# A change to a kernel

A Trainium2 kernel in Tile. Each change is traced through the code before it is run; then its result is given, and at the end why.

## The inputs

From the reference program:

~~~python
D_MODEL = 2048
BATCH = 1
SEQ = 256
DEPTH = 1
HEAD_DIM = 128
ATTN_HEADS = 8
ATTN_KV_HEADS = 2
ATTN_GROUP = ATTN_HEADS // ATTN_KV_HEADS
WINDOW = 128
ATTN_BLOCK = 128
N_BUCKETS = 32
MAX_DISTANCE = 128
DN_HEADS = 8
DN_KEY_DIM = 128
DN_VAL_DIM = 128
CONV_WIDTH = 5
DN_CHUNK = 64
MIX_WIDTH = ATTN_HEADS * HEAD_DIM + DN_HEADS * DN_VAL_DIM
PEER_HEADS = 8
PEER_NKEYS = 128
PEER_EXPERTS = PEER_NKEYS * PEER_NKEYS
PEER_QDIM = 256
PEER_HALF = PEER_QDIM // 2
PEER_TOPK = 16
PEER_BLOCK = 128
DEEPNORM_ALPHA = (2.0 * DEPTH) ** 0.25
DEEPNORM_BETA = (8.0 * DEPTH) ** -0.25
LN_EPS = 1e-5
RMS_EPS = 1e-6
SPLIT_SIZES = (ATTN_HEADS * HEAD_DIM, ATTN_KV_HEADS * HEAD_DIM, ATTN_KV_HEADS * HEAD_DIM,
               DN_HEADS * DN_KEY_DIM, DN_HEADS * DN_KEY_DIM, DN_HEADS * DN_VAL_DIM, DN_HEADS * DN_VAL_DIM,
               2 * DN_HEADS, 2 * DN_HEADS)
IN_WIDTH = int(sum(SPLIT_SIZES))
SPLIT_POINTS = tuple(int(c) for c in np.cumsum(SPLIT_SIZES)[:-1])
def setup_inputs(seed: int = 0) -> dict:
    key = jax.random.key(seed)
    ks = jax.random.split(key, 17)
    f32 = jnp.float32
    nrm = lambda k, shape, scale: jax.random.normal(k, shape, f32) * scale
    x = nrm(ks[0], (BATCH, SEQ, D_MODEL), 1.0)
    w_in = nrm(ks[1], (DEPTH, D_MODEL, IN_WIDTH), D_MODEL ** -0.5)
    conv_w = nrm(ks[2], (DEPTH, CONV_WIDTH, CONV_CH), CONV_WIDTH ** -0.5)
    a_log = jnp.log(jax.random.uniform(ks[3], (DEPTH, 2, DN_HEADS), f32, 1.0, 16.0))
    dt = jnp.exp(jax.random.uniform(ks[4], (DEPTH, 2, DN_HEADS), f32, math.log(1e-3), math.log(1e-1)))
    dt_bias = dt + jnp.log(-jnp.expm1(-dt))
    dn_norm_w = 1.0 + nrm(ks[5], (DEPTH, DN_VAL_DIM), 0.02)
    attn_sink = nrm(ks[6], (DEPTH, ATTN_HEADS), 0.5)
    rel_bias = nrm(ks[7], (N_BUCKETS, ATTN_HEADS), 0.5)
    w_out = nrm(ks[8], (DEPTH, MIX_WIDTH, D_MODEL), MIX_WIDTH ** -0.5 * DEEPNORM_BETA)
    ln1_g = 1.0 + nrm(ks[9], (DEPTH, D_MODEL), 0.02)
    ln1_b = nrm(ks[10], (DEPTH, D_MODEL), 0.02)
    peer_wq = nrm(ks[11], (DEPTH, D_MODEL, PEER_HEADS * PEER_QDIM), D_MODEL ** -0.5)
    peer_keys = nrm(ks[12], (DEPTH, 2, PEER_NKEYS, PEER_HALF), PEER_HALF ** -0.5)
    peer_u = nrm(ks[13], (DEPTH, PEER_EXPERTS, D_MODEL), D_MODEL ** -0.5)
    peer_v = nrm(ks[14], (DEPTH, PEER_EXPERTS, D_MODEL), DEEPNORM_BETA * PEER_HEADS ** -0.5)
    ln2_g = 1.0 + nrm(ks[15], (DEPTH, D_MODEL), 0.02)
    ln2_b = nrm(ks[16], (DEPTH, D_MODEL), 0.02)
    return {"x": x, "w_in": w_in, "conv_w": conv_w, "a_log": a_log, "dt_bias": dt_bias,
            "dn_norm_w": dn_norm_w, "attn_sink": attn_sink, "rel_bias": rel_bias, "w_out": w_out,
            "ln1_g": ln1_g, "ln1_b": ln1_b, "peer_wq": peer_wq, "peer_keys": peer_keys,
            "peer_u": peer_u, "peer_v": peer_v, "ln2_g": ln2_g, "ln2_b": ln2_b}
def setup_inputs(seed=0):
    import zlib
    import numpy as np
    out = dict(_drawn_inputs(seed))
    spreads = {}
    factors = {'dn_norm_w': 7.108, 'attn_sink': 41.436, 'ln2_g': 7.541, 'ln2_b': 7.966, 'rel_bias': 4.424}
    for name, (base, spread) in spreads.items():
        noise = np.random.default_rng([zlib.crc32(name.encode()), seed]).standard_normal(out[name].shape)
        drawn = base * np.exp(spread * noise) if base else spread * noise
        out[name] = __import__('jax').numpy.asarray(drawn.astype(out[name].dtype))
    for name, factor in factors.items():
        out[name] = (out[name] * factor).astype(out[name].dtype)
    return out
~~~

## The kernel

This version passes the check below. Parts that the changes do not touch are left out, as marked.

~~~python
from collections import deque
from contextlib import ExitStack
import numpy as np
import concourse.bass as bass
from concourse import mybir
F32 = mybir.dt.float32
F32R = mybir.dt.float32r
BF16 = mybir.dt.bfloat16
F16 = mybir.dt.float16
U32 = mybir.dt.uint32
I32 = mybir.dt.int32
AF = mybir.ActivationFunctionType
ALU = mybir.AluOpType
AX = mybir.AxisListType
PSUM = bass.MemoryType.PSUM
DRAM = bass.MemoryType.DRAM
P = 128
T = 256
TB = 2
D = 2048
KT = 16
AH = 8
KVH = 2
DH = 8
ALPHA = 2.0 ** 0.25
# ... lines 26 to 30 left out
NJ = 128
JH = 64
AHEAD = 200
ORDER = [0, 1, 4, 5, 2, 6, 7, 3]
LAST = {3: 0, 6: 4, 7: 7}
GROUP = 8
XP = [(0, 1), (1, 3), (4, 4), (8, 4), (12, 4)]
WAV = [(0, 1), (1, 3), (4, 3), (7, 3), (10, 3), (13, 3)]
WARM = 12
WARM1 = 10
UP = 2
DECAYS = {(1, 1): (2, 3), (2, 1): (3, 4), (3, 1): (4, 5), (3, 4): (5, 6), (4, 1): (6, 8)}
EXPS = {(2, 4): (2, 4), (4, 4): (4, 8)}
# ... lines 44 to 53 stand in the diff
    nc = tc.nc
    show = dbg or (lambda *_: None)
    ctx = ExitStack()
    with ctx:
        base = ctx.enter_context(tc.tile_pool(name="base", bufs=1))
        stm = ctx.enter_context(tc.tile_pool(name="stm", bufs=2))
        sml = ctx.enter_context(tc.tile_pool(name="sml", bufs=2))
        psum = ctx.enter_context(tc.tile_pool(name="psum", bufs=4, space=PSUM))
        dram = ctx.enter_context(tc.tile_pool(name="dram", bufs=1, space=DRAM))
        def gps():
            t = psum.tile([P, 512], F32, tag="g", name="gps", bufs=2)
            return t
        turn = [False, 0]
        def fps():
            turn[1] += turn[0]
            return (gps, sps)[turn[1] % 2]()
        def cps():
            t = psum.tile([P, 512], F32, tag="c", name="cps", bufs=4)
            return t
        def sps():
            t = psum.tile([P, 512], F32, tag="s", name="sps", bufs=2)
            return t
        def row(src):
            return bass.AP(tensor=src.tensor, offset=src.offset, ap=[[0, P], [1, D]])
        share = [128]
        depth = [stm, 4]
        def stream(src, w=512, into=None):
            n = src.shape[1]
            raw = stm.tile([P, 1024], F32, tag="raw", name="raw", bufs=3)
            nc.sync.dma_start(raw[:, :n], src)
            parts = []
            for c in range(0, n, w):
                if into:
                    hi, lo = (t[:, c // w] for t in into)
                else:
                    hi = depth[0].tile([P, 512], F32R, tag="hi", name="hi", bufs=depth[1])
                    lo = depth[0].tile([P, 512], F32R, tag="lo", name="lo", bufs=depth[1])
                m = w - share[0]
                with tc.high_priority(offset=AHEAD):
                    nc.scalar.activation(hi[:, :w], raw[:, c:c + w], AF.Copy)
                    nc.vector.tensor_sub(lo[:, :m], raw[:, c:c + m], hi[:, :m].bitcast(F32))
                    if m < w:
                        nc.gpsimd.tensor_sub(lo[:, m:w], raw[:, c + m:c + w], hi[:, m:w].bitcast(F32))
                parts.append((hi, lo))
            return parts
        def stationary(src):
            for half in range(2):
                parts = stream(src[half])
                for k in range(8):
                    hi, lo = parts[k // 4]
                    c = slice(k % 4 * P, k % 4 * P + P)
                    yield half * 8 + k, hi[:, c], lo[:, c]
        def block(src, m2):
            ps = fps()
            for kt, hi, lo in stationary(src):
                big = lambda s, e: nc.tensor.matmul(ps, hi, m2[:, kt].rearrange("p a t -> p (a t)"), start=s, stop=e)
                small = lambda: nc.tensor.matmul(ps[:, :T], lo, m2[:, kt, 0], start=False, stop=False)
# ... lines 111 to 117 left out
        def pieces(src, m2):
            ps = fps()
            for kt, hi, lo in stationary(src):
                for i, (w, s) in enumerate(((hi, 0), (hi, 1), (lo, 0))):
# ... lines 122 to 126 left out
        def narrow(src, m2):
            gen = pieces(src, m2)
            while True:
                try:
                    next(gen)
                except StopIteration as e:
                    return e.value
        def w_out_mms(acc, parts, p, first, last, tbs=(0, 1)):
            for c, (hi, lo) in enumerate(parts):
                for tb in tbs:
                    r = slice(tb * P, tb * P + P)
                    for j, (n, w) in enumerate(((0, hi), (0, lo), (1, hi))):
                        nc.tensor.matmul(acc[tb], mix2[:, p * 2 + c, n, r], w, start=first and c + j == 0,
                                         stop=last and c == 1 and j == 2)
        def w_out_quarter(q, acc):
            for p in ORDER:
                w_out_mms(acc, stream(a["w_out"][q, p]), p, p == ORDER[0], p == ORDER[-1])
                yield
        def gather(ps, out):
            tmp = uw.tile([P, T], F32, tag="tmp", name="tmp")
            nc.scalar.activation(tmp, ps[:, T:], AF.Copy)
            nc.vector.tensor_add(out, ps[:, :T], tmp)
        ident = base.tile([P, P], F32)
# ... lines 150 to 169 left out
        V = nc.vector
        G = nc.gpsimd
        with tc.tile_pool(name="mixp", bufs=1) as mixp:
            mix2 = mixp.tile([P, KT, 2, T], F32R)
            with tc.tile_pool(name="fc", bufs=1) as fc, tc.tile_pool(name="fw", bufs=2) as fw:
# ... lines 175 to 177 left out
                def load_x(k, n):
                    raw = big("xr").rearrange("p (k u) t -> p k (u t)", u=2)[:, :n]
# ... lines 180 to 194 left out
                for m, (k0, n) in enumerate(WAV):
                    if m < len(XP):
                        split_x(*xs[m])
                    parts = stream(a["w_av"][:, k0 * 288:(k0 + n) * 288], 288)
# ... lines 199 to 217 left out
                cut = np.cumsum([0, 16, 16, 2 * P, 120, 3 * P, 1, AH])
                part = [cst[:, i:j] for i, j in zip(cut[:-1], cut[1:])]
# ... lines 220 to 224 left out
                ones = fw.tile([P, P], F32, tag="c2", name="ones", bufs=5)
# ... lines 226 to 293 left out
                split = lambda x: x.rearrange("p (b t) -> p b t", b=TB)
# ... lines 295 to 358 left out
                def substitute(h0):
                    hs = slice(h0, h0 + GROUP)
                    n = GROUP * 16
                    rows = lambda t: t[:n].rearrange("p m i -> p (m i)")
# ... lines 363 to 382 left out
                def chain(h):
                    kq, rv, brk = kqs[:, h], rvs[:, h], brks[:, h]
                    lt = lm[:, h]
                    flat = lambda t: t.rearrange("p m i -> p (m i)")
                    quad = lambda t: t.rearrange("p (m i) -> p m i", m=4)
                    def flip(x):
                        pt = cps()
# ... lines 390 to 392 left out
                    def off(x, li):
                        pp = cps()
# ... lines 395 to 519 left out
                def attend(h, qa):
# ... lines 521 to 552 left out
                    pt = fw.tile([P, 2, T], F32, tag="pt", name="pt", bufs=1)
# ... lines 554 to 613 left out
                for h, n in enumerate((10, 6, 4, 3, 3, 2, 4)):
# ... lines 615 to 618 left out
                def pairs():
                    for h in range(0, DH, 2):
                        for _ in zip(chain(h), chain(h + 1)):
# ... lines 622 to 627 left out
                def attention():
                    qa = yield from query_block(0)
                    for h in range(AH):
                        gen = attend(h, qa)
                        next(gen)
                        yield
                        if h + 1 < AH:
                            qa = yield from query_block(h + 1)
                        for _ in gen:
                            yield
                for k, _ in enumerate(attention()):
# ... lines 639 to 641 left out
                    if k == 6 * AH - 4:
                        accs = [[gps(), gps()]]
                        first = w_out_quarter(0, accs[0])
                    if 6 * AH - 4 <= k < 6 * AH - 1:
                        pump(first, 2)
                for _ in chains:
                    pass
                pump(first, 8)
            show("mix2", mix2.bitcast(F32))
            with tc.tile_pool(name="lnp", bufs=1) as lnp:
                hx = lnp.tile([P, TB, D], F32)
# ... lines 653 to 656 left out
                accs += [[cps(), cps()], [cps(), cps()], [sps(), sps()]]
                st = [lnp.tile([P, 4, 6], F32, name=f"st{tb}") for tb in range(TB)]
                h2 = mpool.tile([P, KT, 2, T], F32R, tag="m2", name="h2")
                def drain(tb, q):
                    c = slice(q * 512, q * 512 + 512)
                    V.scalar_tensor_tensor(hx[:, tb, c], hx[:, tb, c], ALPHA, accs[q][tb], op0=ALU.mult, op1=ALU.add)
# ... lines 663 to 668 left out
                def norm1(tb):
                    if tb:
                        pw = sps()
# ... lines 672 to 674 left out
                    rs, nb, _ = scales(st[tb])
                    for q in range(4):
                        y = hx[:, tb, q * 512:q * 512 + 512]
                        nc.scalar.activation(y, y, AF.Identity, scale=rs, bias=nb)
                        pth = cps()
# ... lines 680 to 683 left out
                        for k in range(4):
                            kt = q * 4 + k
                            V.tensor_scalar(ht[:, k], pv4[:, k], gb1[:, 0, kt:kt + 1], gb1[:, 1, kt:kt + 1],
                                            op0=ALU.mult, op1=ALU.add)
# ... lines 688 to 691 left out
                for _ in w_out_quarter(1, accs[1]):
                    pass
                drains(0)
                held = {}
                for n, _ in enumerate(w_out_quarter(2, accs[2])):
                    if n >= 8 - HOLD:
                        held[ORDER[len(held)]] = hold(ORDER[len(held)])
                drains(1)
                for tb in range(TB):
                    for n, p in enumerate(ORDER):
                        if p not in held:
                            held[p] = hold(p)
                        w_out_mms(accs[3], held[p], p, n == 0, n == 7, (tb,))
                    if tb == 0:
                        drains(2)
                    drain(tb, 3)
                    norm1(tb)
# ... lines 709 to 722 stand in the diff
        jt = up.tile([P, T], F16)
        gp = up.tile([P, 2, T], F16)
        twin = up.tile([P, P, 2], F16)
# ... lines 726 to 736 stand in the diff
        uw = rctx.enter_context(tc.tile_pool(name="uwr", bufs=2))
# ... lines 738 to 743 stand in the diff
            qt = rt.tile([P, T], F32, tag="qt", name="qt", bufs=3)
            nc.scalar.activation(qt, narrow(a["wq"][h * 2 + part], h2), AF.Copy)
            return h, part, qt
        def score(h, part, qt):
            if part == 0:
                scs[h] = [cps(), None]
            pss = scs[h][0]
            for tb in range(TB):
                nc.tensor.matmul(pss[:, (tb * 2 + part) * P:(tb * 2 + part + 1) * P], qt[:, tb * P:tb * P + P],
                                 keys[:, part], start=True, stop=True)
            if part == 1:
                sc = rt.tile([P, TB, 2, P], F32, tag="sc", name="sc", bufs=8)
                nc.scalar.activation(sc.rearrange("p a b c -> p (a b c)"), pss, AF.Copy)
                scs[h][1] = sc
        def top16(src, val, idx, w):
            V.max(val[:, 0:8], src)
            V.max_index(idx[:, 0:8], val[:, 0:8], src)
            V.match_replace(w, val[:, 0:8], src, -3.0e38)
            V.max(val[:, 8:16], w)
            V.max_index(idx[:, 8:16], val[:, 8:16], w)
        def route(h):
            sc = scs[h][1]
            for tb in range(TB):
                sv = rt.tile([P, 2, 16], F32, tag="sv", name="sv")
                si = rt.tile([P, 2, 16], U32, tag="si", name="si")
                w = rt.tile([P, 256], F32, tag="w", name="w")
                for part in range(2):
                    top16(sc[:, tb, part], sv[:, part], si[:, part], w[:, :P])
                yield
                cd = rt.tile([P, 16, 16], F32, tag="cd", name="cd")
                V.tensor_add(cd, sv[:, 0, :, None].to_broadcast([P, 16, 16]),
                             sv[:, 1, None, :].to_broadcast([P, 16, 16]))
                ti = rt.tile([P, 3, 16], U32, tag="ti", name="ti")
                top16(cd.rearrange("p a b -> p (a b)"), rout[tb][2][:, h], ti[:, 0], w)
                V.tensor_single_scalar(ti[:, 1], ti[:, 0], 4, op=ALU.logical_shift_right)
                V.tensor_single_scalar(ti[:, 2], ti[:, 0], 15, op=ALU.bitwise_and)
                ab = rt.tile([P, 2, 16], F16, tag="ab", name="ab")
                V.tensor_copy(ab, ti[:, 1:3])
                sf = rt.tile([P, 2, 16], F16, tag="sf", name="sf")
                V.tensor_copy(sf, si)
                yield
                oh = rt.tile([P, 2, 16, 16], F16, tag="oh", name="oh")
                for part in range(2):
                    V.tensor_tensor(oh[:, part], ab[:, part, :, None].to_broadcast([P, 16, 16]), iota16,
                                    op=ALU.is_equal)
                    V.tensor_tensor(oh[:, part], oh[:, part], sf[:, part, None, :].to_broadcast([P, 16, 16]),
                                    op=ALU.mult)
                    V.tensor_reduce(rout[tb][part][:, h], oh[:, part], axis=AX.X, op=ALU.add)
                yield
        def gates(tb):
            gv = rout[tb][2]
            b8 = lambda x: x.to_broadcast([P, 8, 16])
            top = rt.tile([P, 8, 1], F32, tag="top", name="top")
            V.tensor_copy(top, gv[:, :, 0:1])
            V.tensor_tensor(gv, gv, b8(top), op=ALU.subtract)
            nc.scalar.activation(gv, gv, AF.Exp)
            sm = rt.tile([P, 8], F32, tag="sm", name="sm")
            V.tensor_reduce(sm, gv, axis=AX.X, op=ALU.add)
            V.reciprocal(sm, sm)
            V.tensor_tensor(gv, gv, b8(sm[:, :, None]), op=ALU.mult)
# ... lines 804 to 806 left out
            pr = cps()
            for n in range(3):
                nc.tensor.transpose(pr[:, n * P:n * P + P], rout[tb][n].rearrange("p h s -> p (h s)"), ident)
            r = slice(tb * P, tb * P + P)
# ... lines 811 to 814 left out
            V.scalar_tensor_tensor(gp[:, 1, r], pg, GATE, gp[:, 0, r], op0=ALU.mult, op1=ALU.subtract)
        pair = lambda x, n: x.rearrange("p (g u) -> p g u", u=2)[:, :, None, :].to_broadcast([P, 4, n, 2])
        def one_hot(x):
            t = uw.tile([P, 4, P, 2], F16, tag="oa", name="oa", bufs=1)
            V.tensor_tensor(t, twin[:, None].to_broadcast([P, 4, P, 2]), pair(x, P), op=ALU.is_equal)
            return t
        def spread(stage):
            j0 = JH if stage else 0
            for t0 in range(0, T, 8):
                pgm = cps()
                ts = slice(t0, t0 + 8)
                oa = one_hot(it[:, ts])
                gb = uw.tile([P, 3, 4, JH, 2], F16, tag="gb", name="gb")
                ob = gb[:, 2]
                V.tensor_tensor(ob, twin[:, None, j0:j0 + JH].to_broadcast([P, 4, JH, 2]), pair(jt[:, ts], JH),
                                op=ALU.is_equal)
                for n in range(2):
                    V.tensor_tensor(gb[:, n], ob, pair(gp[:, n, ts], JH), op=ALU.mult)
                for t in range(8):
                    for n in range(2):
# ... lines 835 to 841 stand in the diff
                else:
                    V.scalar_tensor_tensor(dst, pvw, 1 / GATE, dst, op0=ALU.mult, op1=ALU.mult)
                yield
        def u_block(j):
            if routing[0]:
                act = narrow(a["u"][j], h2)
            else:
# ... lines 849 to 953 stand in the diff
                with tc.high_priority(offset=AHEAD):
                    nc.scalar.activation(hi, raw[:, c0:c0 + m], AF.Copy)
                    V.tensor_sub(lo, raw[:, c0:c0 + m], hi.bitcast(F32))
# ... lines 957 to 997 stand in the diff
            for h in range(8):
                for part in range(2):
                    q = q_block(h, part)
                    if last:
                        score(*last)
                    last = q
                    yield
            for j in range(NJ):
                u_block(j)
                if j == 0:
                    score(*last)
# ... lines 1009 to 1014 left out
        next(work), next(work), next(work)
        depth[:] = deep, DEEP
        for h in range(8):
            for n, _ in enumerate(route(h)):
                if n != 3:
                    next(work)
        for tb in range(TB):
            gates(tb)
            next(work)
        rctx.close()
        routing[0] = False
        depth[:] = stm, 4
# ... lines 1027 to 1033 stand in the diff
            while n and extra:
                if next(extra[0], True):
                    extra.pop(0)
                else:
                    n -= 1
        for n, _ in enumerate(spread(1)):
# ... lines 1040 to 1091 stand in the diff
            for k in range(2):
                for n in range(2):
                    nc.sync.dma_start(tail[:, n], hnat_d[n * P:n * P + P]) if k == 0 else None
                    yield
                for n in range(2, 4):
                    nc.sync.dma_start(tail[:, n], row(a["ln2" if k else "ln1"][n - 2]))
                    yield
                if k == 0:
                    for n, op in ((2, ALU.mult), (3, ALU.add)):
                        for c in range(0, D, 1024):
                            nc.gpsimd.tensor_tensor(tail[:, 0:2, c:c + 1024], tail[:, 0:2, c:c + 1024],
                                                    tail[:, n:n + 1, c:c + 1024].to_broadcast([P, TB, 1024]), op=op)
                    for _ in range(16):
                        yield
        def finish_columns(tb, k, c0, c1, rs, nb, pool):
            y = tail[:, tb, c0:c1]
            g, b = tail[:, 2, c0:c1], tail[:, 3, c0:c1]
            if pool:
                nc.scalar.activation(y, y, AF.Identity, scale=rs, bias=nb[0])
                nc.gpsimd.tensor_tensor(y, y, g, op=ALU.mult)
                nc.gpsimd.tensor_tensor(y, y, b, op=ALU.add)
            else:
                V.scalar_tensor_tensor(y, y, nb[1], g, op0=ALU.subtract, op1=ALU.mult)
                V.scalar_tensor_tensor(y, y, rs, b, op0=ALU.mult, op1=ALU.add)
            (nc.scalar if k and pool else nc.sync).dma_start(a["out"][tb * P:tb * P + P, c0:c1], y)
        def combine(tb, scale):
            for n in range(4):
                y = tail[:, tb, n * 512:n * 512 + 512]
                if scale is not None:
                    V.scalar_tensor_tensor(y, y, scale, acc[tb][n], op0=ALU.mult, op1=ALU.add)
                yield V.bn_stats(st[tb][:, n], y)
        def finish_rows(tb, k, scale=ALPHA):
            for _ in combine(tb, scale):
                pass
            rs, nb, mu = scales(st[tb])
            for c0, c1, pool in CUTS[k]:
                finish_columns(tb, k, c0, c1, rs, (nb, mu), pool)
        over = up.tile([P, 1], I32, name="over")
# ... lines 1130 to 1136 stand in the diff
                for _ in load_tail():
                    pass
                for tb in range(TB):
                    y = tail[:, tb]
# ... lines 1141 to 1156 stand in the diff
                    for _ in combine(tb, None):
                        pass
# ... lines 1159 to 1174 stand in the diff
    i = np.arange(P)
    r, c = i[:, None], i[None, :]
    f = np.float32
    tri = np.stack([r <= c, r >= c], 1).astype(f)
    neg = np.where(tri > 0, f(0), f(NEG)).astype(f)
    lvl = np.stack([((r // (2 * b) == c // (2 * b)) & (r // b > c // b)).astype(f) for b in (32, 64)]
                   + [(r // 32 == c // 32).astype(f)], 1)
    return tri, neg, lvl
def _bucket():
    oh = np.zeros((33, 511), np.float32)
    for n in range(511):
# ... lines 1186 to 1189 left out
        else:
            k = d if d < 8 else min(15, 8 + sum(d >= t for t in (12, 16, 23, 32, 46, 64, 91)))
# ... lines 1192 to 1196 left out
def layout(inputs):
    import ml_dtypes
    i = {k: np.asarray(v) for k, v in inputs.items()}
    x = i["x"].reshape(T, D)
# ... lines 1201 to 1205 left out
    r = {
# ... lines 1207 to 1213 left out
        "ln1": np.stack([i["ln1_g"].reshape(D), i["ln1_b"].reshape(D)]),
# ... lines 1215 to 1217 left out
        "u": i["peer_u"][0].reshape(P, NJ, 2, KT // 2, P).transpose(1, 2, 4, 3, 0).reshape(NJ, 2, P, 1024),
        "v": i["peer_v"][0],
        "c_strict": np.triu(np.ones((P, P), np.float32), 1),
        "c_col": np.arange(1, P + 1, dtype=np.float32)[:, None],
        "ln2": np.stack([i["ln2_g"].reshape(D), i["ln2_b"].reshape(D)]),
# ... lines 1223 to 1229 left out
    return {k: np.ascontiguousarray(v) for k, v in r.items()}
def kernel(**inputs):
    import concourse.bacc as _bacc
    import concourse.tile as _tile
    from concourse.bass_utils import run_bass_kernel_spmd as _run
    arrays = layout(inputs)
    nc = _bacc.Bacc("TRN2", target_bir_lowering=False, num_devices=1)
    a = {k: nc.dram_tensor(k, v.shape, mybir.dt.from_np(v.dtype), kind="ExternalInput").ap()
         for k, v in arrays.items()}
    a["out"] = nc.dram_tensor("out", (T, D), F32, kind="ExternalOutput").ap()
# ... lines 1240 to 1242 left out
    return r.results[0]["out"].reshape(1, T, D)
~~~

## The check

Each version is built for the chip and then run in the instruction-level simulator with its race detector on. The run must end, and the outputs must be finite and agree with the reference within bounds. A version can fail by a data race, a semaphore race, a deadlock, NaN or inf, wrong values, a read of memory that it has not written, or a refusal by the build. The simulator fills memory that was never written with NaN and refuses most reads of bytes that still belong to an earlier tile. Tile gives a tile its slot at its first write; tiles of one tag take their slots in the order in which the code first writes them, while other ready work may be reordered; a deadlock over slots is found when the kernel is built. The race detector takes semaphore waits and drains, with what follows from them, as order. Queue order serves between TensorE's matmuls and transposes, except in the row-tile case below; on another engine it does not order a compute instruction's write after an earlier compute instruction's read, whatever the distance. It also counts as data races, when nothing orders them, two engines on one PSUM bank and 32-partition quadrant, reads included; two matmuls from different row tiles of one tiling mode into one bank and quadrant; and two Pool instructions in which different Q7 cores both read or both write the same 16 partitions, the cores being counted from each operand's start partition. A wait on an engine's compute instruction covers its earlier compute instructions. Most reads of SBUF or PSUM bytes last written under another tensor's name are refused, padding included.

## Change 1, to the kernel above

~~~diff
--- before.py
+++ after.py
@@ -44,10 +44,14 @@
 DEEP = 8
 LATE = 4
 HOLD = 4
-CAP = 40
 NL = JH * P
-READY = 27
-MIX = 29
+CB = 26
+CX = 14
+CT = CB + 2 * CX
+MIX = 45
+SWITCH = 6
+RAWS = 5
+LATE_X = 7
 CUTS = [[(0, 512, 0), (1024, 1536, 1), (512, 1024, 0), (1536, 2048, 1)],
         [(1664, 2048, 1), (0, 640, 0), (640, 1280, 0), (1280, 1664, 0)]]
 def build(tc, a, dbg=None):
@@ -709,14 +713,13 @@
         show("hnat", hnat_d)
         up = ctx.enter_context(tc.tile_pool(name="up", bufs=1))
         slots = []
-        cell = lambda h, j, tb: slots[1][:, tb, j] if h else slots[0][tb][:, j]
         strict = up.tile([P, P], F32)
         nc.gpsimd.dma_start(strict, a["c_strict"])
         one = up.tile([P, 2], F32)
         V.memset(one, 1.0)
-        totals = up.tile([P, 4], F32)
-        ids = [[[up.tile([P, CAP], U32, name=f"id{n}{h}{tb}") for n in "vw"] for tb in range(TB)] for h in range(2)]
-        rows_d = [[dram.tile([NL + 1, P], F32, name=f"rows{h}{tb}") for tb in range(TB)] for h in range(2)]
+        totals = up.tile([P, 2], F32)
+        ids = [[up.tile([P, CT], U32, name=f"id{n}{h}") for n in "vw"] for h in range(2)]
+        rows_d = [dram.tile([NL + 1, T], F32, name=f"rows{h}") for h in range(2)]
         iota = up.tile([P, P], F16)
         nc.gpsimd.dma_start(iota, a["c_iota"])
         it = up.tile([P, T], F16)
@@ -726,11 +729,6 @@
         V.tensor_copy(twin, iota[:, :, None].to_broadcast([P, P, 2]))
         col = up.tile([P, 1], F32)
         nc.gpsimd.dma_start(col, a["c_col"])
-        zero = up.tile([1, P], F32)
-        V.memset(zero, 0.0)
-        for h in range(2):
-            for tb in range(TB):
-                nc.gpsimd.dma_start(rows_d[h][tb][NL:NL + 1], zero)
         iota16 = iota[:, None, :16].to_broadcast([P, 16, 16])
         rctx = ExitStack()
         deep = rctx.enter_context(tc.tile_pool(name="deep", bufs=1))
@@ -738,6 +736,10 @@
         rt = rctx.enter_context(tc.tile_pool(name="rt", bufs=2))
         keys = rt.tile([P, 2, P], F32, tag="keys", name="keys", bufs=1)
         nc.gpsimd.dma_start(keys, a["keysT"])
+        zero = rt.tile([1, T], F32, tag="zero", name="zero", bufs=1)
+        V.memset(zero, 0.0)
+        for h in range(2):
+            nc.gpsimd.dma_start(rows_d[h][NL:NL + 1], zero)
         rout = [[rt.tile([P, 8, 16], F32, tag=f"r{n}{tb}", name="rout", bufs=1) for n in "ijg"] for tb in range(TB)]
         scs = {}
         def q_block(h, part):
@@ -835,7 +837,7 @@
                         nc.tensor.matmul(pgm[:, t * JH:t * JH + JH], oa[:, t // 2, :, t % 2],
                                          gb[:, n, t // 2, :, t % 2], start=n == 0, stop=n == 1)
                 c = slice(t0 % P, t0 % P + 8)
-                dst = slots[1][:, t0 // P, :, c] if stage else slots[0][t0 // P][:, :, c]
+                dst = slots[stage][:, :, t0 // P, c]
                 pvw = pgm.rearrange("p (t j) -> p j t", t=8)
                 if stage:
                     nc.scalar.activation(dst, pvw, AF.Copy, scale=1 / GATE)
@@ -849,105 +851,138 @@
                 act = uw.tile([P, T], F32, tag="act", name="act")
                 gather(block(a["u"][j], h2), act)
             if j < JH:
-                for tb in range(TB):
-                    nc.scalar.activation(cell(0, j, tb), act[:, tb * P:tb * P + P], AF.Gelu)
+                nc.scalar.activation(slots[0][:, j], act.rearrange("p (b t) -> p b t", b=TB), AF.Gelu)
             else:
-                nc.scalar.activation(act, act, AF.Gelu)
-                both = slots[1][:, :, j - JH]
-                (V if light[0] else nc.gpsimd).tensor_tensor(both, both, act.rearrange("p (b t) -> p b t", b=TB),
+                out = uw.tile([P, T], F32, tag="act", name="act") if routing[0] else act
+                nc.scalar.activation(out, act, AF.Gelu)
+                both = slots[1][:, j - JH]
+                (V if light[0] else nc.gpsimd).tensor_tensor(both, both, out.rearrange("p (b t) -> p b t", b=TB),
                                                             op=ALU.mult)
         light = [False]
         routing = [True]
-        def send(h, tb, j0, j1):
-            src = slots[1][:, tb, j0:j1] if h else slots[0][tb][:, j0:j1]
-            nc.gpsimd.dma_start(rows_d[h][tb][:NL].rearrange("(i j) t -> i j t", j=JH)[:, j0:j1], src)
-        def positions(h, tb):
-            used = up.tile([P, JH], F32, tag="used", name="used")
-            for j0 in range(0, JH, 8):
-                src = slots[1][:, tb, j0:j0 + 8] if h else slots[0][tb][:, j0:j0 + 8]
-                V.tensor_reduce(used[:, j0:j0 + 8], src, axis=AX.X, op=ALU.max, apply_absolute_value=True)
-                yield
-            V.tensor_single_scalar(used, used, 0.0, op=ALU.not_equal)
+        def send(h, j0, j1):
+            nc.gpsimd.dma_start(rows_d[h][:NL].rearrange("(i j) t -> i j t", j=JH)[:, j0:j1],
+                                slots[h][:, j0:j1].rearrange("p j b t -> p j (b t)"))
+        def number(h):
+            use = up.tile([P, 4, JH], F32, tag="use", name="use")
+            both, only = use[:, 0], (use[:, 1], use[:, 2])
+            for tb in range(TB):
+                for j0 in range(0, JH, 8):
+                    V.tensor_reduce(only[tb][:, j0:j0 + 8], slots[h][:, j0:j0 + 8, tb], axis=AX.X,
+                                    op=ALU.max, apply_absolute_value=True)
+                    yield
+            pair2 = use[:, 1:3]
+            V.tensor_single_scalar(pair2, pair2, 0.0, op=ALU.not_equal)
+            V.tensor_mul(both, only[0], only[1])
+            V.tensor_tensor(pair2, pair2, use[:, None, 0].to_broadcast([P, TB, JH]), op=ALU.subtract)
+            yield
             pc = sps()
-            nc.tensor.matmul(pc[:JH, 0:2], used, one, start=True, stop=True)
-            cnt = up.tile([JH, 1], F32, tag="cnt", name="cnt")
-            V.tensor_copy(cnt, pc[:JH, 0:1])
+            for c in range(3):
+                nc.tensor.matmul(pc[:JH, 2 * c:2 * c + 2], use[:, c], one, start=True, stop=True)
+            cnt = up.tile([JH, 3], F32, tag="cnt", name="cnt")
+            V.tensor_copy(cnt, pc[:JH, 0:6:2])
+            yield
             pp = sps()
-            nc.tensor.matmul(pp[:, :JH], strict, used, start=True, stop=False)
-            nc.tensor.matmul(pp[:, :JH], cnt.to_broadcast([JH, P]), strict[:JH, :JH], start=False, stop=True)
-            V.tensor_scalar(used, used, 1.0, -4.0 * NL, op0=ALU.subtract, op1=ALU.mult)
-            rank = up.tile([P, 3, JH], U32, tag="rank", name="rank")
-            V.tensor_tensor(rank[:, 0], pp[:, :JH], used, op=ALU.add)
-            pt = sps()
-            nc.tensor.matmul(pt[:, 0:2], cnt.to_broadcast([JH, P]), one[:JH], start=True, stop=True)
-            n = h * 2 + tb
-            V.tensor_copy(totals[:, n:n + 1], pt[:, 0:1])
-            V.tensor_single_scalar(rank[:, 1], rank[:, 0], 127, op=ALU.bitwise_and)
-            V.tensor_single_scalar(rank[:, 2], rank[:, 0], 7, op=ALU.logical_shift_right)
+            for c in range(3):
+                r = pp[:, c * JH:c * JH + JH]
+                nc.tensor.matmul(r, strict, use[:, c], start=True, stop=False)
+                nc.tensor.matmul(r, cnt[:, c:c + 1].to_broadcast([JH, P]), strict[:JH, :JH], start=False, stop=True)
+            for c in range(3):
+                nc.tensor.matmul(pp[:, 256 + 2 * c:258 + 2 * c], cnt[:, c:c + 1].to_broadcast([JH, P]), one[:JH],
+                                 start=True, stop=True)
+            tot = up.tile([P, 3], F32, tag="tot", name="tot")
+            V.tensor_copy(tot, pp[:, 256:262:2])
+            exc = up.tile([P, 3], F32, tag="exc", name="exc")
+            V.tensor_scalar(exc[:, 1:3], tot[:, 1:3], float(CX * P), 0.0, op0=ALU.subtract, op1=ALU.max)
+            V.tensor_tensor(exc[:, 0:1], tot[:, 0:1], exc[:, 1:2], op=ALU.add)
+            V.tensor_tensor(totals[:, h:h + 1], exc[:, 0:1], exc[:, 2:3], op=ALU.add)
+            rank = up.tile([P, 2, JH], U32, tag="rank", name="rank")
+            place = up.tile([P, JH], F32, tag="place", name="place")
+            tmp = use[:, 3]
+            V.tensor_tensor(place, pp[:, 0:JH], both, op=ALU.mult)
+            for c, first in ((1, tot[:, 0:1]), (2, exc[:, 0:1])):
+                base = float((CB + (c - 1) * CX) * P)
+                move = up.tile([P, 1], F32, tag="move", name="move")
+                V.tensor_scalar_add(move, first, -base - CX * P)
+                V.tensor_scalar(tmp, pp[:, c * JH:c * JH + JH], CX * P - 0.5, move, op0=ALU.is_ge, op1=ALU.mult)
+                V.scalar_tensor_tensor(tmp, pp[:, c * JH:c * JH + JH], base, tmp, op0=ALU.add, op1=ALU.add)
+                V.tensor_tensor(tmp, tmp, use[:, c], op=ALU.mult)
+                V.tensor_tensor(place, place, tmp, op=ALU.add)
+            V.tensor_tensor(tmp, use[:, 0], use[:, 1], op=ALU.add)
+            V.tensor_tensor(tmp, tmp, use[:, 2], op=ALU.add)
+            V.tensor_scalar(tmp, tmp, 1.0, -4.0 * NL, op0=ALU.subtract, op1=ALU.mult)
+            V.tensor_tensor(rank[:, 0], place, tmp, op=ALU.add)
+            V.tensor_single_scalar(rank[:, 1], rank[:, 0], 7, op=ALU.logical_shift_right)
+            V.tensor_single_scalar(rank[:, 0], rank[:, 0], 127, op=ALU.bitwise_and)
             part = up.tile([P, 2, JH], F16, tag="part", name="part")
-            V.tensor_copy(part, rank[:, 1:3])
+            V.tensor_copy(part, rank)
             yield
-            got = up.tile([P, 2, CAP], F32, tag="got", name="got")
+            got = up.tile([P, 2, CT], F32, tag="got", name="got")
+            flat = got.rearrange("p n c -> p (n c)")
             for j0 in range(0, JH, 8):
                 js = slice(j0, j0 + 8)
                 oa = one_hot(part[:, 0, js])
-                rc = uw.tile([P, 3, 4, JH, 2], F16, tag="gb", name="rc")[:, :, :, :CAP]
-                V.tensor_tensor(rc[:, 0], twin[:, None, :CAP].to_broadcast([P, 4, CAP, 2]), pair(part[:, 1, js], CAP),
+                rc = uw.tile([P, 3, 4, JH, 2], F16, tag="gb", name="rc")[:, :, :, :CT]
+                V.tensor_tensor(rc[:, 0], twin[:, None, :CT].to_broadcast([P, 4, CT, 2]), pair(part[:, 1, js], CT),
                                 op=ALU.is_equal)
                 V.tensor_scalar_mul(rc[:, 1], rc[:, 0], col)
-                V.tensor_tensor(rc[:, 2], rc[:, 0], pair(iota[:, js], CAP), op=ALU.mult)
+                V.tensor_tensor(rc[:, 2], rc[:, 0], pair(iota[:, js], CT), op=ALU.mult)
+                yield
                 pi = sps()
                 for t in range(8):
-                    nc.tensor.matmul(pi[:, :2 * CAP], oa[:, t // 2, :, t % 2], rc[:, 1:3, t // 2, :, t % 2],
+                    nc.tensor.matmul(pi[:, :2 * CT], oa[:, t // 2, :, t % 2], rc[:, 1:3, t // 2, :, t % 2],
                                      start=t == 0, stop=t == 7)
-                flat = got.rearrange("p n c -> p (n c)")
                 if j0:
-                    V.tensor_add(flat, pi[:, :2 * CAP], flat)
+                    V.tensor_add(flat, pi[:, :2 * CT], flat)
                 else:
-                    V.tensor_copy(flat, pi[:, :2 * CAP])
-                yield
-            none = up.tile([P, CAP], F32, tag="none", name="none")
+                    V.tensor_copy(flat, pi[:, :2 * CT])
+            none = place[:, :CT]
             V.tensor_single_scalar(none, got[:, 0], 0.0, op=ALU.is_equal)
-            V.tensor_scalar(got[:, 1], got[:, 1], 1.0, float(h * JH - P), op0=ALU.mult, op1=ALU.add)
-            w = up.tile([P, CAP], F32, tag="wid", name="wid")
+            V.tensor_scalar_add(got[:, 1], got[:, 1], float(h * JH - P))
+            w = use[:, 0, :CT]
             V.scalar_tensor_tensor(w, got[:, 0], float(P), got[:, 1], op0=ALU.mult, op1=ALU.add)
-            V.tensor_scalar_max(ids[h][tb][0], w, 0.0)
+            V.tensor_scalar(ids[h][0], w, 0.0, float(P * NJ - 1), op0=ALU.max, op1=ALU.min)
             V.scalar_tensor_tensor(w, got[:, 0], float(JH), got[:, 1], op0=ALU.mult, op1=ALU.add)
             V.tensor_scalar_add(w, w, float(P - JH - h * JH))
-            V.scalar_tensor_tensor(ids[h][tb][1], none, float(NL + JH), w, op0=ALU.mult, op1=ALU.add)
+            V.scalar_tensor_tensor(w, none, float(NL + JH), w, op0=ALU.mult, op1=ALU.add)
+            V.tensor_scalar(w, w, 0.0, float(NL), op0=ALU.max, op1=ALU.min)
+            V.tensor_copy(ids[h][1][:, :CB], w[:, :CB])
+            for tb in range(TB):
+                r = slice(CB + tb * CX, CB + tb * CX + CX)
+                V.tensor_scalar(ids[h][1][:, r], w[:, r], 2.0, float(tb), op0=ALU.mult, op1=ALU.add)
             yield
-        sctx = [ctx.enter_context(ExitStack()) for _ in range(2)]
-        slots.append([None, None])
-        for tb in (1, 0):
-            slots[0][tb] = sctx[1 - tb].enter_context(tc.tile_pool(name=f"sp0{tb}", bufs=1, side="right")).tile(
-                [P, JH, P], F32, name=f"slots0{tb}")
+        sctx = ctx.enter_context(ExitStack())
+        slots.append(sctx.enter_context(tc.tile_pool(name="sp0", bufs=1, side="right")).tile(
+            [P, JH, TB, P], F32, name="slots0"))
         acc = [None, None]
         experts = a["v"]
-        def rows_of(w, h, tb, k):
-            t = w["pool"].tile([P, 2, P], F32, tag="w", name="w")
-            for c in range(2):
-                nc.gpsimd.indirect_dma_start(
-                    out=t[:, c], out_offset=None, in_=rows_d[h][tb],
-                    in_offset=bass.IndirectOffsetOnAxis(ap=ids[h][tb][1][:, k * 2 + c:k * 2 + c + 1], axis=0))
+        def fetch_rows(h, c, tbs):
+            n = len(tbs) * P
+            t = vs.tile([P, T], F32, tag="w", name="w", bufs=3)
+            nc.gpsimd.indirect_dma_start(
+                out=t[:, :n], out_offset=None, in_=rows_d[h].rearrange("r (k t) -> (r k) t", t=n),
+                in_offset=bass.IndirectOffsetOnAxis(ap=ids[h][1][:, c:c + 1], axis=0))
             return t
-        def row_parts(w, t, n):
-            wh = w["pool"].tile([P, 2, P], F32R, tag="wh", name="wh")
-            wl = w["pool"].tile([P, 2, P], F32R, tag="wl", name="wl")
+        def row_parts(t, n):
+            wh = vs.tile([P, T], F32R, tag="wh", name="wh", bufs=3)
+            wl = vs.tile([P, T], F32R, tag="wl", name="wl", bufs=3)
             nc.scalar.activation(wh[:, :n], t[:, :n], AF.Copy)
             V.tensor_sub(wl[:, :n], t[:, :n], wh[:, :n].bitcast(F32))
             return wh, wl
-        def fetch(w, h, tb, c):
-            raw = w["pool"].tile([P, D], F32, tag="vraw", name="vraw", bufs=w["raw"])
+        def raw_tile():
+            return vs.tile([P, D], F32, tag="vraw", name="vraw", bufs=RAWS)
+        def fetch(h, c):
+            raw = raw_tile()
             nc.gpsimd.indirect_dma_start(
                 out=raw, out_offset=None, in_=experts,
-                in_offset=bass.IndirectOffsetOnAxis(ap=ids[h][tb][0][:, c:c + 1], axis=0))
+                in_offset=bass.IndirectOffsetOnAxis(ap=ids[h][0][:, c:c + 1], axis=0))
             return raw
-        def halves(w, raw):
-            m = w["cols"]
+        def halves(raw):
+            m = 1024 if deep_v else 512
             for c0 in range(0, D, m):
-                if w["split"]:
-                    hi = w["pool"].tile([P, m], F32R, tag="vhi", name="vhi", bufs=w["split"])
-                    lo = w["pool"].tile([P, m], F32R, tag="vlo", name="vlo", bufs=w["split"])
+                if deep_v:
+                    hi = deep_v[0].tile([P, m], F32R, tag="vhi", name="vhi", bufs=4)
+                    lo = deep_v[0].tile([P, m], F32R, tag="vlo", name="vlo", bufs=4)
                 else:
                     hi = stm.tile([P, m], F32R, tag="hi", name="hi", bufs=4)
                     lo = stm.tile([P, m], F32R, tag="lo", name="lo", bufs=4)
@@ -957,41 +992,42 @@
                 for n in range(m // 512):
                     r = slice(n * 512, n * 512 + 512)
                     yield c0 // 512 + n, hi[:, r], lo[:, r]
-        def add(out, wh, wl, parts, first, last):
+        def add(tbs, wh, wl, parts, first, last):
             for n, hi, lo in parts:
-                for i, (x, y) in enumerate(((wh, hi), (wh, lo), (wl, hi))):
-                    nc.tensor.matmul(out[n], x, y, start=first and i == 0, stop=last and i == 2)
-        kit = [None]
-        def value_sum(h, tb, first, last):
-            n = CAP // 2
-            rows, parts, raws = {}, {}, {}
-            def load(k):
-                if k < n:
+                for k, tb in enumerate(tbs):
+                    c = slice(k * P, k * P + P)
+                    for i, (x, y) in enumerate(((wh, hi), (wh, lo), (wl, hi))):
+                        nc.tensor.matmul(acc[tb][n], x[:, c], y, start=tb in first and i == 0,
+                                         stop=tb in last and i == 2)
+        deep_v = []
+        def value_sum(items):
+            raws, rows, parts = {}, {}, {}
+            def get(c):
+                if c < len(items):
                     with tc.high_priority(offset=AHEAD):
-                        rows[k] = kit[0], rows_of(kit[0], h, tb, k)
-            def cut(k):
-                if k < n:
-                    w, t = rows.pop(k)
-                    parts[k] = row_parts(w, t, 2)
-            def top_up(c):
-                while c < CAP and sum(w is kit[0] for w, _ in raws.values()) < kit[0]["raw"] - 1:
+                        raws[c] = fetch(*items[c][:2])
+            def load(c):
+                if c < len(items):
                     with tc.high_priority(offset=AHEAD):
-                        raws[c] = kit[0], fetch(kit[0], h, tb, c)
-                    c += 1
-                return c
-            upto = top_up(0)
+                        rows[c] = fetch_rows(*items[c])
+            def cut(c):
+                if c < len(items):
+                    parts[c] = row_parts(rows.pop(c), len(items[c][2]) * P)
+            for c in range(RAWS - 1):
+                get(c)
             load(0)
             load(1)
+            cut(0)
             yield
-            cut(0)
-            for c in range(CAP):
-                w, raw = raws.pop(c)
-                upto = top_up(upto)
-                if c % 2 == 0:
-                    cut(c // 2 + 1)
-                    load(c // 2 + 2)
-                wh, wl = parts[c // 2]
-                add(acc[tb], wh[:, c % 2], wl[:, c % 2], halves(w, raw), first and c == 0, last and c == CAP - 1)
+            ever = [min(c for c, x in enumerate(items) if tb in x[2]) for tb in range(TB)]
+            over = [max(c for c, x in enumerate(items) if tb in x[2]) for tb in range(TB)]
+            for c, (h, k, tbs) in enumerate(items):
+                cut(c + 1)
+                load(c + 2)
+                wh, wl = parts.pop(c)
+                add(tbs, wh, wl, halves(raws.pop(c)), [tb for tb in tbs if ever[tb] == c],
+                    [tb for tb in tbs if over[tb] == c])
+                get(c + RAWS - 1)
                 yield
         def blocks():
             last = None
@@ -1027,7 +1063,7 @@
         uctx = ExitStack()
         uw = uctx.enter_context(tc.tile_pool(name="uw", bufs=2))
         sp1 = uctx.enter_context(tc.tile_pool(name="sp1", bufs=1))
-        slots.append(sp1.tile([P, TB, JH, P], F32, name="slots1"))
+        slots.append(sp1.tile([P, JH, TB, P], F32, name="slots1"))
         share[0] = 256
         extra = []
         def more(n):
@@ -1040,52 +1076,62 @@
             next(work)
             more(1)
             if n == 15:
-                extra.append(positions(1, 0))
+                extra.append(number(1))
         while done[0] < JH:
             next(work)
             more(1)
-        more(JH)
+        routing[0] = True
+        def mixed(h, tb, n):
+            both = [(h, c, (0, 1)) for c in range(CB)]
+            ones = [(h, CB + tb * CX + c, (tb,)) for c in range(CX)]
+            for k, x in enumerate(both):
+                yield x
+                yield from ones[k * n // CB:(k + 1) * n // CB]
+            yield from ones[n:]
+        items = [(0, CB + c, (0,)) for c in range(CX)] + list(mixed(0, 1, CX)) + list(mixed(1, 1, CX))
+        late = [(1, CB + c, (0,)) for c in range(CX)]
+        for k, x in enumerate(late[:-LATE_X]):
+            items.insert(len(items) - 3 * k - 2, x)
+        items += late[-LATE_X:]
         sp = spread(0)
-        steps = 0
-        vs = va = None
         for b in range(NJ - JH):
             next(work)
-            for _ in range((b + 1) * 4 // 3 - b * 4 // 3):
-                if next(sp, True) is None:
-                    steps += 1
-                    if steps % 16 == 0:
-                        tb = steps // 16 - 1
-                        for j0 in range(0, JH, 16):
-                            send(0, tb, j0, j0 + 16)
-                        extra.append(positions(0, tb))
-            more(2)
-            if b == 24:
-                extra.append(positions(1, 1))
-            if b % 8 == 1 and b > 8:
-                for tb in range(TB):
-                    send(1, tb, b - 9, b - 1)
-            if b == READY:
+            if b < 32:
+                next(sp)
+            if b == 20:
+                more(JH)
+                routing[0] = False
+                extra.append(number(0))
+            if b == 31:
+                for _ in sp:
+                    pass
+            if b == 32:
+                for j0 in range(0, JH, 16):
+                    send(0, j0, j0 + 16)
+            if b < 28:
+                more(1)
+            elif b >= 32:
+                more(2)
+            if b == MIX - 3:
+                sctx.close()
+                vs = sctx.enter_context(tc.tile_pool(name="vs", bufs=2, side="right"))
+                acc[0] = [cps() for _ in range(4)]
+            if b == MIX - 1:
                 light[0] = True
                 share[0] = 128
-                sctx[1].close()
-                vs = sctx[1].enter_context(tc.tile_pool(name="vs", bufs=2, side="right"))
-                kit[0] = dict(pool=vs, raw=3, split=0, cols=512)
-                acc[0] = [cps() for _ in range(4)]
-                va = value_sum(0, 0, True, False)
+                va = value_sum(items)
                 next(va)
-            if b >= MIX:
+            if b % 8 == 1 and b > 8:
+                send(1, b - 9, b - 1)
+            if b >= MIX and (b + 1) * CX // (NJ - JH - MIX) > b * CX // (NJ - JH - MIX):
                 next(va)
-                if b % 8 == 0:
-                    next(va)
-        for tb in range(TB):
-            send(1, tb, JH - 8, JH)
-        more(JH)
-        for _ in va:
-            pass
+        send(1, JH - 8, JH)
         acc[1] = [gps(), gps(), sps(), sps()]
+        for _ in range(SWITCH):
+            next(va)
         uctx.close()
         vw = ctx.enter_context(tc.tile_pool(name="vw", bufs=2))
-        kit[0] = dict(pool=vw, raw=4, split=3, cols=1024)
+        deep_v.append(vw)
         tail = mpool.tile([P, 4, D], F32, tag="m2", name="tail")
         st = [vw.tile([P, 4, 6], F32, name=f"st{tb}", bufs=1) for tb in range(TB)]
         def load_tail():
@@ -1130,7 +1176,7 @@
         def any_over():
             most = up.tile([P, 1], F32, name="most")
             V.reduce_max(most, totals, axis=AX.X)
-            V.tensor_single_scalar(over, most, CAP * P + 0.5, op=ALU.is_gt)
+            V.tensor_single_scalar(over, most, CB * P + 0.5, op=ALU.is_gt)
         def fallback():
             rv = nc.values_load(over[0:1, 0:1], min_val=0, max_val=1)
             with tc.If(rv > 0):
@@ -1141,16 +1187,15 @@
                     V.tensor_scalar_mul(y, y, ALPHA)
                     for h in range(2):
                         with tc.For_i(0, JH, 1) as j:
-                            w = kit[0]
-                            t = w["pool"].tile([P, 2, P], F32, tag="w", name="w")
-                            nc.sync.dma_start(t[:, 0:1], rows_d[h][tb][:NL].rearrange("(i j) t -> i j t", j=JH)[
-                                :, bass.ds(j, 1)])
-                            raw = w["pool"].tile([P, D], F32, tag="vraw", name="vraw", bufs=w["raw"])
+                            t = vs.tile([P, T], F32, tag="w", name="w", bufs=3)
+                            nc.sync.dma_start(t[:, None, :P], rows_d[h][:NL].rearrange("(i j) t -> i j t", j=JH)[
+                                :, bass.ds(j, 1), tb * P:tb * P + P])
+                            raw = raw_tile()
                             nc.sync.dma_start(raw.rearrange("p (o d) -> p o d", o=1),
                                               experts.rearrange("(i j) d -> i j d", j=NJ)[
                                                   :, h * JH:h * JH + JH][:, bass.ds(j, 1)])
-                            wh, wl = row_parts(w, t, 1)
-                            add(acc[tb], wh[:, 0], wl[:, 0], halves(w, raw), True, True)
+                            wh, wl = row_parts(t, P)
+                            add((tb,), wh, wl, halves(raw), (tb,), (tb,))
                             for n in range(4):
                                 z = tail[:, tb, n * 512:n * 512 + 512]
                                 V.tensor_add(z, z, acc[tb][n])
@@ -1159,16 +1204,13 @@
                 for k, tb in enumerate((1, 0)):
                     finish_rows(tb, k, None)
         tails = load_tail()
-        def tick(gen):
-            for _ in gen:
-                next(tails, None)
-        tick(value_sum(0, 1, True, False))
-        tick(value_sum(1, 1, False, True))
-        any_over()
-        vc = value_sum(1, 0, False, True)
-        next(vc)
-        finish_rows(1, 0)
-        tick(vc)
+        left = len(items) - CX - SWITCH
+        for n, _ in enumerate(va):
+            next(tails, None)
+            if n == 4:
+                any_over()
+            if n == left - 1 - LATE_X:
+                finish_rows(1, 0)
         finish_rows(0, 1)
         fallback()
 def _masks():
~~~

### Trace

1. The hunks, in order.
- Constants: CAP and READY go; CB=26, CX=14, CT=54, MIX=45, SWITCH=6, RAWS=5, LATE_X=7.
- `ids` is [P,54] per half; `rows_d[h]` is [8193,256]; `totals` is [P,2].
- `zero` moves to pool `rt` as [1,256].
- `spread`: `dst` follows the layout [P,JH,TB,P].
- `u_block`: one Gelu for j<64; for j≥64 a new tag-`act` tile while `routing[0]`.
- `send` covers both token blocks; `number(h)` replaces `positions`, using three `sps` allocations plus eight `pi`.
- `slots0` is one 64 KiB tile in `sp0`.
- `fetch_rows`, `row_parts`, `raw_tile` allocate from `vs`; `halves` uses `stm` or `vw`; `add` loops over `tbs`.
- `value_sum(items)` is one generator of 108 items.
- The b loop is retimed; `routing[0]` is True for b≤20.
- The fallback and the tail loop are adapted.

2. `sps` turns (tag "s", 2 slots). Can a `block` accumulator and `number` deadlock over slots? `u_block` contains no yield, so its `fps()` tile is written and read within one `next(work)`. In `number`, `pc` is read by `tensor_copy(cnt, ...)` before the yield. `pp` is last read in the c loop before its yield, and each `pi` is added into `flat` before the next iteration's yield. In `u_block` and `number` no PSUM tile is held across a yield.

3. Groups inside `pp`. For c=0,1,2 the columns are 0:64, 64:128, 128:192, each with start then stop, finished before the next start. The totals go to 256:258, 258:260, 260:262, each start+stop. The Trainium skill, "PSUM — Partial Sum Buffer", states that a start clears bits and leaves data, so finished columns survive. Do row tiles collide? The K=128 matmul and the K=64 matmul both begin at partition 0, so there is no second row tile. The reads `pc[:JH, 0:6:2]` and `pp[:, 256:262:2]` hit written columns, and each VectorE instruction has one PSUM input.

4. `rc` (tag "gb", pool `uw`, 2 slots) now lives across a yield. number(1) has 16+1+1+1+8+1=28 yields and starts at n=15 of spread(1), giving 16 steps for n=16..31. The rest fall in the `while` loop and the `more(1)` calls for b<20. If a `spread` step intervenes, it takes the other `gb` slot. But `oa` has bufs=1 and is also held across the yield. Sequence: `number` writes oa (A) and yields; `next(sp)` calls `one_hot`, which writes oa (B); then the matmuls reading A are traced. B waits for A's release. A's readers are TensorE matmuls needing `pi`. B's readers, the `pgm` matmuls, are earlier in trace order. Tile may reorder ready work, and A's matmuls depend only on A, `rc` and an `sps` slot, so a cycle is not forced. Does the overlap occur at all? See step 5.

5. Count for number(0). It is appended at b=20 and `more(1)` follows at once, so b=20..27 gives 8 steps. b=28..31 gives none, and from b=32 there are 2 per trip. The one-hot part begins at step 20, which is b=37, after `sp` is exhausted at b=31. For number(1), steps 17–28 fall in the `while` loop if at least 12 trips remain. The value of `done[0]` depends on lines 1009–1014, which are left out. By the printed calls, `work` yields 16 q-steps and then blocks. Before the loop there are 3 + 8·5 (route yields 6, minus n=3) + 2 + 32 = 77 calls, so about 61 blocks are done and about 3 trips remain. number(1) then reaches step 19 near b=0, and its `oa` phase interleaves with spread(0) in b=0..8. The reorder argument of step 4 is therefore what it rests on. The pause at b=28..31 concerns number(0) only.

6. Does number read finished data? number(1) reduces `slots[1][:, j, tb=0]` in steps 1–8 (n=16..23), after spread steps 0..15 have written tb 0. It reduces tb=1 in steps 9–16, that is n=24..31. Spread(1) step n writes tokens 8n..8n+7 for all j, so tb 1 is complete only at n=31. At n=24 the reduce `slots[1][:, 0:8, 1]` reads all 128 tokens of block 1, while only tokens 128..199 (steps 16..24) have been written. The stage 1 write is `activation(dst, pvw, Copy)`, the first write of those bytes. The printed loop is `next(work); more(1); if n == 15: append`, and `more` runs `next(extra[0], True)`, which returns None at a yield, so each call takes one step. Step 1 is at n=16 and step 9 at n=24. Columns 72..127 of tb 1 are then unwritten. `sp1` is opened after `rctx.close()`, so those bytes last belonged to tiles of the closed pools, or to none. The old code ran `positions(1, 1)` only at b=24. The read is certain on every schedule, since dependencies follow trace order and the later writes wait on this read.

7. number(0) has the same shape. tb=0 is reduced at b=20..27, after spread steps 0..15 are done. tb=1 is reduced from b=32, after `sp` finishes. The pause covers this half; the first half of the program has no such pause in the printed loop.

8. `u_block` with `routing[0]` True at j≥64: `out` is a fresh [P,T] tile, written by Gelu from PSUM and read by Pool from SBUF, which is legal. `both` is [P,2,128] and matches.

9. Item counts. There are 14 + 40 + 40 + 14 = 108 items. In-loop `next(va)` runs for b=45..63: floor(64·14/19)=47 minus floor(45·14/19)=33 gives 14 calls, covering exactly the tb-0 items, so `acc[1]` is set before item 14. `left`=88; at n=80 item 100 is done, and items 101..107 are tb-0 only. The inserts at len−2, len−5 and so on leave a tb-1 item last among the first 101, so `finish_rows(1, 0)` follows its stop.

10. Indices. Single-block rows use 2w+tb ≤ 16385 in a view of 16386 rows, and the zero row is T wide. `ids[0]` finishes at step 28, b=41, before `value_sum` starts at b=44. `send(0)` at b=32 precedes `sctx.close()` at b=42.

11. Space. `vs` holds 40+9 KiB in place of the 64 KiB `sp0`. The total with `vw` (32 KiB) cannot be formed.

12. Weighing. The certain fault is step 6: the tb=1 reduce in number(1) reads bytes of `slots1` before spread(1) writes them. A slot cycle over `oa` or a space refusal would be met earlier, at build, but each is only possible. The bytes are either stale under another tile's name or unwritten, so the forecast is a refused read.

Verdict before the run: it reads memory that it has not written, or goes out of bounds (chance of passing: 6 in 100).

### Result

The version read memory that it had not written, or went out of bounds.

~~~text
RuntimeError: Attempt to read data for sbuf tensor slots1_10186 (id: 1506) accessed memory that's potentially conflicting with
  - lo_10017 (line 94, 
~~~

## Trying a fix

Step 6 found this: `slots1_10186` (id 1506) is the tile that `number(1)` reduces, and `lo_10017` (line 94, cut there) the earlier owner. The repair must finish `spread(1)` before the first `tb` 1 reduce; appending eight trips later does so, and `number(0)` already pauses.

~~~diff
--- before.py
+++ after.py
@@ -1076,5 +1076,5 @@
             next(work)
             more(1)
-            if n == 15:
+            if n == 23:
                 extra.append(number(1))
         while done[0] < JH:
~~~

The `tb` 0 reduces fall at n=24 to 31; the `tb` 1 reduces follow the last `spread(1)` step. Twenty steps remain: even with no trip of the `while` loop, b=0 to 19 hold them, and `more(JH)` flushes any rest. New risk: more one-hot steps interleave with `spread(0)` over the single `oa` slot. That pattern likely existed in the build that ran. Pools and totals stay unchanged; a later fault may still be hidden. Chance of passing: 84 in 100.

The patched version passed the check.

The pass confirms that appending at `n == 23` cures the fault; the patched version was not run on a chip. It gives up the overlap of trips 16 to 23 with the block 0 reduces. Queueing `number(1)` after the loop would order it too. The forecast's "more one-hot steps interleave" guesses at the left-out lines that set `done[0]`: with step 5's three trips all eight interleave either way, now at b=9 to 16.

## Why change 1 failed

The check's rule decides: most reads of bytes last written under another tensor's name are refused, this reduce's among them. Dependencies follow trace order, so a reduce traced before the writes it needs cannot wait for them.

The original kernel was protected because `positions(1, 0)` read block 0 only and `positions(1, 1)` was queued at `b == 24`, after `spread(1)` had ended.

On a chip the use flags would come from stale bytes (not run). Nonzero leftovers would mark up to 56·128=7168 entries; with all of them marked the total is at least 7168−1792=5376 > `CB * P + 0.5`, so `fallback()` might recompute the output; harm to the result is not settled.

The trace in hindsight. Step 6 decided it; its counts hold.

Step 1 is false in "three `sps` allocations plus eight `pi`": `number` makes two, `pc` and `pp`, plus eight `pi`. Step 6's "ran `positions(1, 1)` only at b=24" is inexact: it was queued there, after that trip's `more(2)`, so its first step came at b=25 at the earliest.

The result settles two doubts: the build found no slot cycle over `oa` (steps 4, 5) and no lack of space (step 11). The patched version keeps `oa` held across the yield and the same pools.

Step 5's "about 61 blocks" and "about 3 trips" rested on left-out lines for `done[0]`; step 8's PSUM source for `act` rested on the left-out end of `pieces`.

To carry over. When two per-block generators are merged into one that is stepped inside a producer loop, number its yields against the loop's trips and check, at each step that reads the later block, that the producer's writes of all the bytes which that step reads have already been traced.
